# A change to a kernel

A Trainium2 kernel in raw Bass. Each change is traced through the code before it is run; then its result is given, and at the end why.

## The inputs

From the reference program:

~~~python
D_MODEL = 1024
BATCH = 1
SEQ = 512
DEPTH = 1
RET_HEADS = 4
RET_QK_DIM = 128
RET_V_DIM = 256
RET_CHUNK = 128
RET_QK_WIDTH = RET_HEADS * RET_QK_DIM
RET_V_WIDTH = RET_HEADS * RET_V_DIM
ROPE_BASE = 10000.0
SGU_GROUPS = 4
SGU_GROUP_DIM = 256
SGU_CHUNK = 128
SGU_WIDTH = SGU_GROUPS * SGU_GROUP_DIM
IN_WIDTHS = (RET_QK_WIDTH, RET_QK_WIDTH, RET_V_WIDTH, RET_V_WIDTH, SGU_WIDTH, SGU_WIDTH, D_MODEL, D_MODEL)
IN_WIDTH = 7168
IN_SPLITS = (512, 1024, 2048, 3072, 4096, 5120, 6144)
PEER_HEADS = 8
PEER_N_KEYS = 128
PEER_N_EXPERTS = PEER_N_KEYS * PEER_N_KEYS
PEER_KEY_DIM = 256
PEER_HALF = PEER_KEY_DIM // 2
PEER_TOPK = 16
PEER_TOKEN_BLOCK = 128
N_MOD = 6
EPS = 1e-6
_first_inputs = first_inputs
_narrow_inputs = first_inputs
CHUNK = 64
GDN_HEADS = 4
GDN_DK = 128
GDN_DV = 128
CONV_W = 4
GLA_HEADS = 4
GLA_DK = 64
GLA_DV = 128
GLA_RANK = 16
GLA_NORMALIZER = 16.0
HGRN_HEADS = 4
HGRN_EXPAND = 128
HGRN_DV = 128
LB_FLOOR = 1e-30
N_EXPERTS = 16
N_GROUPS = 4
def setup_inputs(seed=0):
    out = dict(first_inputs(seed))
    for name, value in second_inputs(seed + 1).items():
        if name != "x":
            out[name + "_2"] = value
    for name, value in third_inputs(seed + 2).items():
        if name != "x":
            out[name + "_3"] = value
    return out
def setup_inputs(seed=0):
    import zlib
    import numpy as np
    out = dict(_drawn_inputs(seed))
    spreads = {}
    factors = {}
    for name, (base, spread) in spreads.items():
        noise = np.random.default_rng([zlib.crc32(name.encode()), seed]).standard_normal(out[name].shape)
        drawn = base * np.exp(spread * noise) if base else spread * noise
        out[name] = __import__('jax').numpy.asarray(drawn.astype(out[name].dtype))
    for name, factor in factors.items():
        out[name] = (out[name] * factor).astype(out[name].dtype)
    return out
~~~

## The kernel

This version passes the check below. Parts that the changes do not touch are left out, as marked.

~~~python
from collections import namedtuple
from contextlib import ExitStack, contextmanager
from itertools import count
import numpy as np
import concourse.bass as bass
from concourse import mybir
F32 = mybir.dt.float32
U32 = mybir.dt.uint32
F32R = mybir.dt.float32r
ACT = mybir.ActivationFunctionType
ALU = mybir.AluOpType
AX = mybir.AxisListType
P = 128
SEQ = 512
NT = SEQ // P
D = 1024
KD = D // P
BANK = 512
# ... lines 19 to 22 left out
PIECE = KD // 2 * BANK
# ... lines 24 to 28 left out
def stage(nc, name, *signals):
    sems = [nc.alloc_semaphore(f"{name}_{s}") for s in signals]
    clear_retired(nc)
    with nc.Block(no_gpsimd_drain=True) as block:
        yield (block, *sems)
    RETIRED.extend(sems)
# ... lines 35 to 54 left out
    half = cut.shape[1] // 2
# ... lines 56 to 58 left out
        c, half = divmod(core.loaded, 2)
# ... lines 60 to 69 left out
    first = core.taken
# ... lines 71 to 74 left out
    start, core.splits = core.splits, min(end, 2 * len(core.plan))
# ... lines 76 to 80 left out
def split_piece(nc, core, dve, c, half, cols=PIECE):
    if isinstance(c, int):
        if c >= len(core.plan):
            return
        cols = core.plan[c][1][half].shape[1] * core.plan[c][1][half].shape[2]
    dve.wait_ge(core.landed[half], 16 * (c + 1))
    if not isinstance(c, int) or c > 0:
        if half == 0:
            dve.wait_ge(core.used, c)
        else:
            dve.wait_ge(core.products, QUARTERS * c)
    split(nc, dve, core.raw[:, half, 0:cols], core.high[:, half, 0:cols], core.low[:, half, 0:cols]).then_inc(core.split[half], 1)
def cast_piece(nc, core, act, c, half):
    cols = core.plan[c][1][half].shape[1] * core.plan[c][1][half].shape[2]
    act.wait_ge(core.landed[half], 16 * (c + 1))
    if half == 0:
        act.wait_ge(core.used, c)
    else:
        act.wait_ge(core.products, QUARTERS * c)
    return nc.scalar.copy(core.high[:, half, 0:cols], core.raw[:, half, 0:cols])
def low_piece(nc, core, dve, c, half, cast, number):
    cols = core.plan[c][1][half].shape[1] * core.plan[c][1][half].shape[2]
    dve.wait_ge(cast, number)
    nc.vector.tensor_tensor(core.low[:, half, 0:cols], core.raw[:, half, 0:cols], core.high[:, half, 0:cols].bitcast(F32), ALU.subtract).then_inc(core.split[half], 1)
# ... lines 105 to 127 left out
def project(nc, core, name, xT, runs, kt=KD, loads=(), beside=None, aside=None, after=None, deferred=False):
    firsts = [take(core, r[0], r[1]) for r in runs]
    base = firsts[0]
    start = plan_splits(core, 2 * core.taken + (0 if deferred else 1))
    idle = lambda turn, odd: turn - (base + (base % 2 != odd)) // 2 + 1
    bank = lambda odd, t: core.ps[:, 4 * odd + t, :]
# ... lines 134 to 284 left out
    def __init__(self, signals, tables, pe=None, act=None, dve=None, pool=None, loads=()):
        self.signals, self.tables, self.loads = signals, tables, loads
        self.pe, self.act, self.dve, self.pool = pe, act, dve, pool
class Pace:
    def __init__(self, part, eng, sems):
        self.steps, self.done = part(eng, *sems) if part is not None else iter(()), 0
    def until(self, number):
        advance(self.steps, number - self.done)
        self.done = max(self.done, number)
# ... lines 294 to 296 left out
def turning(nc, core, y, yT, pair):
    bank = lambda n: core.ps[:, pair[n // 2 % 2] + n % 2, :]
# ... lines 299 to 308 left out
    def copy(act, t, turned, copied):
        for n in mine(t):
            act.wait_ge(turned, n + 1)
            nc.scalar.copy(yT[0][transposed_bank(KD, n)], view(n)).then_inc(copied, 1)
    def rest(dve, t, copied, cleared):
        for n in mine(t):
            at = transposed_bank(KD, n)
            dve.wait_ge(copied, n + 1)
            nc.vector.tensor_tensor(yT[1][at], view(n), yT[0][at].bitcast(F32), ALU.subtract).then_inc(cleared, 1)
    return turn, copy, rest
PAIRED = [(0, 0), (1, 0), (0, 1), (1, 1), (2, 0), (3, 0), (2, 1), (3, 1)]
def project_along(nc, core, name, xT, runs, banks, side, kt=KD):
    firsts = [take(core, r[0], r[1]) for r in runs]
    chunks = [(first + j, j, run) for run, first in zip(runs, firsts) for j in range(run[1])]
    base = firsts[0]
    start = plan_splits(core, 2 * core.taken + 1)
# ... lines 325 to 332 stand in the diff
                sp.dma_start(dst, src).then_inc(sems[0], 16)
            load_ahead(core, sp, core.splits + 2)
        @block.tensor
        def _(pe):
            pace = Pace(side.pe, pe, sems)
            for i, (c, _, (_, _, layout, _)) in enumerate(chunks):
                for g, (t, half) in enumerate(paired):
                    pace.until(side.tables["pe"][len(paired) * i + g])
                    n = NT * i + t
                    if half == 0 and n >= len(banks):
                        pe.wait_ge(freed, n - len(banks) + 1)
# ... lines 344 to 359 left out
            pace.rest()
        @block.vector
        def _(dve):
# ... lines 363 to 372 stand in the diff
                if c + 1 < core.taken:
                    pace.until(side.tables["dve"][2 * i + 1])
                    split_piece(nc, core, dve, c + 1, 1)
            pace.rest()
# ... lines 377 to 386 stand in the diff
                    pace.until(side.tables["act"][NT * i + t])
                    act.wait_ge(core.products, QUARTERS * c + t + 1)
                    if how[0] == "stash":
                        if stashes >= NT:
                            act.wait_ge(stashed[t], 16 * (stashes // NT))
                        nc.scalar.copy(core.stage_rows[:, t, :], bank(NT * i + t)).then_inc(evacuated, 1)
                        stashes += 1
                        act.wait_ge(evacuated, stashes)
                        act.dma_start(how[1][j][:, t, :], core.stage_rows[:, t, :]).then_inc(stashed[t], 16)
                        act.sem_inc(freed, 1)
                    else:
                        nc.scalar.activation(how[2](t, j), bank(NT * i + t), how[1]).then_inc(freed, 1)
            pace.rest()
            for n in range(NT if stashing else 0):
                act.wait_ge(stashed[n], 16 * (stashes // NT))
        if side.pool is not None:
            @block.gpsimd
            def _(pool):
                Pace(side.pool, pool, sems).rest()
# ... lines 406 to 414 left out
        done = nc.vector.scalar_tensor_tensor(out[:, back:], u[:, 0:SEQ - back], tap(width - 1 - back), out[:, back:], ALU.mult, ALU.add)
# ... lines 416 to 423 left out
def transpose_tile(nc, core, t, nf, src, transposed):
    groups = nf // 4
    for half in range(groups):
        bank = (groups * t + half) % 8
# ... lines 428 to 432 left out
    t, half = divmod(n, nf // 4)
# ... lines 434 to 436 left out
def copy_transposed(nc, core, act, nf, dst, transposed, copied=None):
    for n in range(NT * nf // 4):
        act.wait_ge(transposed, n + 1)
        done = nc.scalar.copy(dst[transposed_bank(nf, n)], transposed_view(core, n))
        if copied is not None:
            done.then_inc(copied, 1)
def rest_of_transposed(nc, core, dve, nf, parts, copied):
    for n in range(NT * nf // 4):
        at = transposed_bank(nf, n)
        dve.wait_ge(copied, n + 1)
        nc.vector.tensor_tensor(parts[1][at], transposed_view(core, n), parts[0][at].bitcast(F32), ALU.subtract)
def transpose(nc, core, name, src, dst, nf=KD):
# ... lines 449 to 459 left out
def row_stats(nc, core, dve, src, mv, width, groups, first=0):
# ... lines 461 to 474 left out
def inverse_root(nc, core, pool, v, eps, ready, done, number=0):
# ... lines 476 to 479 left out
def norm(nc, core, name, src, dst, dstT, eps, rms, gain, shift, rows=()):
# ... lines 481 to 538 left out
def closing(nc, core, name, src, yT, how, x, h, eps, rms, gain, shift, loads=(), rows=()):
    first = take(core, name, 2)
    start = plan_splits(core, 2 * core.taken + 1)
    bank = lambda t, j: core.ps[:, 4 * j + t, :]
# ... lines 543 to 545 left out
    part = lambda t, j: x[:, t, j * BANK:(j + 1) * BANK]
# ... lines 547 to 708 left out
RET_QK_DIM = 128
SGU_GROUPS, SGU_DIM = 4, 256
# ... lines 711 to 817 left out
    signals = ("ada_used", "ada_landed0", "ada_landed1")
    def pool_part(pool, used, *landed):
        for n, (part, k) in enumerate(lines):
# ... lines 821 to 824 left out
        for n, (part, k) in enumerate(lines):
# ... lines 826 to 834 left out
    H = RET_HEADS
    ra, rb, weights = core.row_b[:, 0:512], core.row_b[:, 512:1024], core.tmp
    decay = rot[:, :, 0:SEQ]
# ... lines 838 to 843 left out
    signals = ("rotated", "transposed", "moved", "spread", "cleared", "decay_loaded", "scored", "weighted", "summed", "copied")
# ... lines 845 to 968 left out
    turn, copy, rest = turning(nc, core, y, yT, (4, 6))
    loads = [(core.row_a[:], d["ret_gn_g"][0, :].partition_broadcast(P)), (core.row_b[:], d["norm2_g"][0, :].partition_broadcast(P))]
    part = lambda g: y[:, g // RET_HEADS, (g % RET_HEADS) * RET_DV:(g % RET_HEADS + 1) * RET_DV]
# ... lines 972 to 1013 left out
    turn, copy, rest = turning(nc, core, u, yT, (6, 4))
# ... lines 1015 to 1180 left out
    H, K, Q = UNIT_HEADS, TOPK, UNIT_PICKS
    rows = d["peer_uv"]
    gate2, product_tmp = mod[:, 5, :], mod[:, 4, :]
    first = take(core, "peer_q", UNITS)
# ... lines 1185 to 1648 left out
def gated_heads(nc, core, y, gate, gain, width, before=None):
# ... lines 1650 to 1655 left out
    def dve_part(dve, var_ready, root_ready):
# ... lines 1657 to 1660 left out
        part = lambda g: y[:, g // heads, (g % heads) * width:(g % heads + 1) * width]
# ... lines 1662 to 1675 left out
        if gate is not None:
            for t in range(NT):
                nc.vector.tensor_tensor(y[:, t, :], y[:, t, :], gate[:, t, :], ALU.mult)
    return pool_part, dve_part
def decay_strips(nc, row, edge, minus_col, out):
    for s in range(NT):
        nc.scalar.activation(strip(out, s, 0, P), edge[:, s, :], ACT.Exp, bias=minus_col(s))
        if s < NT - 1:
# ... lines 1684 to 1694 stand in the diff
    row = over(nc, diag, "spread_row", [P, 2, SEQ])
# ... lines 1696 to 1707 stand in the diff
        pe.wait_ge(on.picks, 1)
        for f in range(N):
            pe.wait_ge(on.squared, f + 1)
            mm = nc.tensor.matmul(core.ps[0:N, 0, :], pick[:, f, :], squares[:, f, :], start=f == 0, stop=f == N - 1)
# ... lines 1712 to 1720 left out
        pe.wait_ge(on.unit_scaled, N)
# ... lines 1722 to 1726 left out
        def score(half, n, m):
            h, turn = head(half, n), 4 * half + 2 * n + m
            for s in range(NT):
                if n or m:
                    pe.wait_ge(on.applied, NT * (turn - 1) + s + 1)
                nc.tensor.matmul(core.ps[:, 1 + s, 0:SEQ - s * P], qkvT[:, H + h, s * P:(s + 1) * P],
                                 qkvT[:, (H + h, h)[m], s * P:], start=True, stop=True).then_inc(on.scored, 1)
        for half in range(2):
# ... lines 1735 to 1748 left out
            for level in range(LEVELS):
                turn = 2 * (LEVELS * half + level)
                for g in range(2):
                    pe.wait_ge(on.masked, turn + g + 1)
                    if level:
# ... lines 1754 to 1766 stand in the diff
                    mm.then_inc(on.second, 1)
                    yield
            for t in range(NT):
                if t:
                    pe.wait_ge(on.stored, NT * half + t)
                    for n in range(2):
                        h = head(half, n)
# ... lines 1774 to 1776 left out
                    mm.then_inc(on.gathered, 1)
                yield
                pe.wait_ge(on.sided, NT * half + t + 1)
                for n in range(2):
                    mm = nc.tensor.matmul(core.ps[:, 1, n * P:(n + 1) * P], invT[:, 4 * n + t, :], rhs[:, n, :], start=True, stop=True)
                mm.then_inc(on.solved, 1)
                yield
            pe.wait_ge(on.stored, NT * (half + 1))
            for n in range(2):
# ... lines 1786 to 1790 left out
                mm.then_inc(on.output, 1)
            yield
    def pool_part(pool, *sems):
        on = on_signals(*sems)
# ... lines 1795 to 1803 left out
        for part, spread in enumerate((on.units_spread0, on.units_spread1)):
# ... lines 1805 to 1810 left out
        for s in range(ROW_TILES):
            pool.wait_ge(on.updated, s + 1)
            if s == 2 * LEVELS - 2:
                pool.wait_ge(on.decayed, 2)
                pool.wait_ge(on.masked, 2 * LEVELS)
# ... lines 1816 to 1819 left out
    def act_part(act, *sems):
        on = on_signals(*sems)
        for f in range(N):
            nc.scalar.activation(squares[:, f, :], qkvT[:, f, :], ACT.Square).then_inc(on.squared, 1)
# ... lines 1824 to 1832 left out
        nc.scalar.activation(g_tmp[:], g_tmp[:], ACT.Ln, bias=1.0).then_inc(on.logged, 1)
        yield
        nc.scalar.activation(a_rate[:], a_rate[:], ACT.Exp)
        nc.scalar.activation(beta_row[:], beta_row[:], ACT.Sigmoid)
        act.drain().then_inc(on.rated, 1)
        yield
        for half in range(2):
            for n in range(2):
                act.wait_ge(on.edged, 2 * half + n + 1)
                decay_strips(nc, row[:, n, :], edge, lambda s: cols[:, kind_minus, head(half, n), s:s + 1], attn[:, n])
                act.drain().then_inc(on.decayed, 1)
                yield
            for t in range(NT):
                act.wait_ge(on.solved, NT * half + t + 1)
                nc.scalar.activation(u[:, t, 2 * half * P:(2 * half + 2) * P], core.ps[:, 1, 0:2 * P], ACT.Copy, scale=-1.0).then_inc(on.stored, 1)
                yield
            for n in range(2):
                h = head(half, n)
                act.wait_ge(on.output, 2 * half + n + 1)
                nc.scalar.copy(o[:, :, h * P:(h + 1) * P], core.ps[:, 2 + n, :].rearrange("p (t f) -> p t f", t=NT)).then_inc(on.copied, 1)
            yield
    def dve_part(dve, *sems):
        on = on_signals(*sems)
        def scale_unit(f):
            dve.wait_ge((on.units_spread0, on.units_spread1)[f // H], 16)
            nc.vector.scalar_tensor_tensor(qkvT[:, f, :], qkvT[:, f, :], GDN_DK ** -0.5 if f < H else 1.0, squares[:, f, :], ALU.mult, ALU.mult).then_inc(on.unit_scaled, 1)
        nc.vector.tensor_scalar(g_row[:], g_row[:], 1.0, dt_bias[:], ALU.mult, ALU.add).then_inc(on.shifted, 1)
# ... lines 1860 to 1892 left out
        def make_edge(half, n):
# ... lines 1894 to 1896 left out
            nc.vector.tensor_tensor(edge[:], row[:, n, :].rearrange("p (s t) -> p s t", s=NT),
                                    core.causal[:].unsqueeze(1).to_broadcast([P, NT, P]), ALU.add).then_inc(on.edged, 1)
        def apply_decay(half, n, m):
            dve.wait_ge(on.decayed, 2 * half + n + 1)
            dve.drain()
            dst = (keys, attn)[m]
            for s in range(NT):
                dve.wait_ge(on.scored, NT * (4 * half + 2 * n + m) + s + 1)
                nc.vector.tensor_tensor(strip(dst[:, n, :], s), core.ps[:, 1 + s, 0:SEQ - s * P], strip(attn[:, n, :], s), ALU.mult).then_inc(on.applied, 1)
        def copy_blocks(n):
            dve.drain()
# ... lines 1908 to 1920 stand in the diff
            make_edge(half, 1)
            yield
            copy_blocks(0)
            yield
            apply_decay(half, 0, 1)
            yield
# ... lines 1927 to 1932 stand in the diff
            yield
            apply_decay(half, 1, 1)
            yield
            for level in range(LEVELS):
# ... lines 1937 to 1949 stand in the diff
                    dve.drain().then_inc(on.updated, 1)
                    yield
            for t in range(NT):
                if t:
                    dve.wait_ge(on.gathered, (NT - 1) * half + t)
# ... lines 1955 to 1962 left out
                done.then_inc(on.sided, 1)
                yield
    return Side(signals, DELTA_ORDER, pe_part, act_part, dve_part, pool_part)
def keep_tokens(nc, core, d):
    def pool_part(pool, kept, zeroed):
        pool.dma_start(core.kept_h, core.h[:]).then_inc(kept, 16)
        nc.gpsimd.memset(core.one_row[:], 1.0)
        nc.gpsimd.memset(core.causal[:], 0.0)
        nc.gpsimd.memset(core.tile_row[:], 1.0).then_inc(zeroed, 1)
        pool.wait_ge(zeroed, 1)
        nc.gpsimd.affine_select(out=core.causal[:], in_=core.causal[:], compare_op=ALU.is_ge, fill=-1e30,
                                base=0, pattern=[[1, P]], channel_multiplier=-1)
        nc.gpsimd.memset(core.tile_row[:].rearrange("p (t n) -> p t n", t=NT)[:, :, 0], 0.0)
        pool.wait_ge(kept, 16)
    def dve_part(dve, kept, zeroed):
        yield
    return ("kept", "zeroed"), pool_part, dve_part, None, None
STASHED = ("ag", "bqk", "bv", "cf", "cq", "ci", "bg", "cg")
# ... lines 1981 to 2006 stand in the diff
    HALF = SEQ // 2
    tiles = lambda a: a.rearrange("p (t n) -> p t n", t=NT)
    pairs_of = lambda a, level: a.rearrange("p (b i) -> p b i", i=2 << level)
# ... lines 2010 to 2019 left out
    with buffers(nc, keys=[P, AHEAD, SEQ], queries=[P, AHEAD, HALF], scores=[P, 2, H, SEQ], q_tile=[P, SEQ], far=[P, FAR, P],
                 bias=[P, FAR], cross=[P, H, FAR, P]) as (keys, queries, scores, q_tile, far, bias, cross):
        signals = ("zeroed_keys", "zeroed_scores", "summed", "differed", "raised", "keyed", "scored", "placed", "referred", "raised_far", "far_ready",
# ... lines 2023 to 2053 left out
        def dve_part(dve, loaded, zeroed_keys, zeroed_scores, summed, differed, raised, keyed, scored, placed, referred, raised_far, far_ready,
# ... lines 2055 to 2070 left out
            def place_step(step):
                u, level = steps[step]
                dve.wait_ge(scored, step + 1)
                if step % STEPS == 0:
                    dve.wait_ge(zeroed_scores, min(u + 1, 2))
                    if u >= 2:
                        dve.wait_ge(output, u - 1)
# ... lines 2078 to 2099 left out
            def far_keys(u):
                heads, q, k, cum, last = units[u]
                dve.wait_ge(raised_far, u + 1)
                nc.vector.tensor_tensor(q_tile[:], q_tile[:], q, ALU.mult)
                for n, (s, t) in enumerate(far_pairs):
                    done = nc.vector.tensor_tensor(far[:, n, :], far[:, n, :], k[:, s * P:(s + 1) * P], ALU.mult)
# ... lines 2106 to 2112 stand in the diff
            for step, (u, level) in enumerate(steps):
                spot = step % STEPS
                if step + 2 < len(steps):
# ... lines 2116 to 2125 left out
        def act_part(act, loaded, zeroed_keys, zeroed_scores, summed, differed, raised, keyed, scored, placed, referred, raised_far, far_ready,
# ... lines 2127 to 2146 left out
            def copy_far(u, n, part):
                act.wait_ge(far_scored, 2 * (H * u + n) + part + 1)
                if u:
                    act.wait_ge(output, u)
                mine = far_part(part)
                width = mine.stop - mine.start
                nc.scalar.copy(cross[:, n, mine, :], core.ps[:, far_bank(part), 0:width * P].rearrange("p (n t) -> p n t", n=width)).then_inc(crossed, 1)
            def finish(u):
                act.wait_ge(output, u + 1)
                for n, (_, _, col) in enumerate(units[u][0]):
                    done = nc.scalar.copy(o[:, :, col:col + P], core.ps[:, out_bank(u, n), :].rearrange("p (t f) -> p t f", t=NT))
# ... lines 2158 to 2164 stand in the diff
                    raise_drop(step + 3)
                if spot == 0:
                    raise_far(u)
# ... lines 2168 to 2174 left out
        def pe_part(pe, loaded, zeroed_keys, zeroed_scores, summed, differed, raised, keyed, scored, placed, referred, raised_far, far_ready,
                  far_scored, crossed, output, stored):
            def score(step):
# ... lines 2178 to 2181 left out
                if level == LAST:
                    for t in range(NT):
                        at = slice(t * P, (t + 1) * P)
# ... lines 2185 to 2195 left out
            def apply(u):
# ... lines 2197 to 2199 left out
                for n, (_, _, col) in enumerate(units[u][0]):
                    for t in range(NT):
                        at = slice(t * P, (t + 1) * P)
# ... lines 2203 to 2274 left out
LB, LOG_LB, MINUS_LOG_LB, REST, LOG_REST, EXP, TMP = range(7)
def hgrn_bound(nc, core, k, q, logs, lb, number):
    H = 4
# ... lines 2278 to 2321 left out
    H = 4
# ... lines 2323 to 2369 left out
def branch_features(nc, core, o, gate, gain, share, oT, squash_share, tables, loads, ahead, bound=None):
    heads = GDN_HEADS
    mv = core.mv[:, 0:NT * heads, :]
    bank = lambda t: core.ps[:, 4 + t, :]
    view = lambda t: bank(t).rearrange("p (f t) -> p f t", f=4)
    signals = ("squashed", "var_ready", "root_ready", "normed", "turned", "copied", "come")
# ... lines 2376 to 2412 left out
    def dve_part(dve, loaded, squashed, var_ready, root_ready, normed, turned, copied, come, *more):
        part = lambda g: o[:, g // heads, (g % heads) * P:(g % heads + 1) * P]
# ... lines 2415 to 2422 left out
        for t in range(NT):
# ... lines 2424 to 2427 left out
            nc.vector.tensor_tensor(o[:, t, :], o[:, t, :], gate[:, t, :], ALU.mult).then_inc(normed, 1)
# ... lines 2429 to 2431 left out
        for t in range(NT):
            dve.wait_ge(copied, t + 1)
            at = (slice(None), slice(None), slice(t * P, (t + 1) * P))
# ... lines 2435 to 2439 left out
def second_mixer(nc, core, d):
    with buffers(nc, o=[P, NT, SEQ], gain=[P, P], lr=[16, SEQ]) as (o, gain, lr):
        def close(name, gain_name, gate_name, runs, out_plan, squash_share, ahead=(), bound=None, decay=None):
            with buffers(nc, gate=[P, NT, SEQ], oT=([P, 2, 4, SEQ], F32R)) as (gate, oT):
                lb_load = [bound[1]] if bound is not None else []
                project_along(nc, core, f"{name}_gates", core.hT, runs, (0, 1, 2, 3),
                              branch_features(nc, core, o, gate, gain[:], core.h, two_parts(oT), squash_share, BRANCH_FEATURES if squash_share else GLA_FEATURES if bound is not None else HGRN_FEATURES,
# ... lines 2447 to 2453 stand in the diff
        delta_branch(nc, core, d, lr, o)
        with buffers(nc, masks=[P, LEVELS, P], qkT=[P, 4, SEQ], v=[P, NT, SEQ], w2=[16, 256], b2=[P, 2], logs=[P, 2, SEQ], last=[P, 2, NT]) as (
                masks, qkT, v, w2, b2, logs, last):
            close("gdn", "gdn_norm_2", "ag", [stash("bg"), stash("cg")], "br_a", True,
                  [(qkT[:], core.stash["bqk"]), (v[:], core.stash["bv"]), (w2[:], d["gla_w2_2"][0]), (b2[:], d["gla_b2_c_2"]), (masks[:], d["const_levels"])],
                  decay=lambda gate: gla_decay(nc, core, lr, qkT, w2, b2, logs, last))
            gla_branch(nc, core, o, masks, qkT, v, last, [early("mb")])
        with buffers(nc, masks=[P, LEVELS, P], q=[P, 4, SEQ], logs=[P, 4, SEQ], v=[P, NT, SEQ], k=[P, 4, SEQ], last=[P, 4, NT], lb=[P, 7, 4]) as (
                masks, q, logs, v, k, last, lb):
            inputs = [(logs[:], core.stash["cf"]), (q[:], core.stash["cq"]), (v[:], core.stash["ci"]), (masks[:], d["const_levels"])]
            close("gla", "gla_norm_2", "bg", [share("mb")], "br_b", False, inputs,
                  bound=(hgrn_bound(nc, core, k, q, logs, lb, len(inputs)), (lb[:, TMP, :], d["hgrn_lb_c_2"])),
                  decay=lambda gate: hgrn_decay(nc, core, logs, lb, last, gate))
# ... lines 2467 to 2472 left out
def choose_experts(nc, core, d, combine, chosen):
    first = take(core, "router", 1)
    start = plan_splits(core, 2 * core.taken)
    n = NT * GROUPS
    with buffers(nc, score_row=[EXPERTS, SEQ], score=[P, NT, EXPERTS], sel=[P, NT, EXPERTS], bias=[P, EXPERTS], pair_sums=[P, n, 6], best=[P, n], beats=[P, n, 4, 4],
                 same=[P, n, 4, 4], rank=[P, n, 4], g_rank=[P, n], total=[P, NT], before=[P, 4, 4]) as (
            score_row, score, sel, bias, pair_sums, best, beats, same, rank, g_rank, total, before):
        with stage(nc, "choose", "loaded", "squashed", "turned") as (block, loaded, squashed, turned):
            @block.sync
            def _(sp):
                sp.dma_start(bias[:], d["router_bias_2"].partition_broadcast(P)).then_inc(loaded, 16)
                sp.dma_start(before[:], d["const_before"].partition_broadcast(P)).then_inc(loaded, 16)
# ... lines 2485 to 2551 left out
    with buffers(nc, before=[P, P], resets=[P, NT, EXPERTS], order=[P, NT, EXPERTS], number=[P, EXPERTS], whole=([P, EXPERTS], U32),
                 tiles=[P, EXPERTS], base=[P, EXPERTS], place_f=[P, NT, EXPERTS], mine=[P, NT, EXPERTS], part=[P, NT, EXPERTS],
                 row_f=[P, NT, 2], slot_steps=[P, ROW_TILES], piece_steps=[P, PIECES], reached=[P, ROW_TILES, EXPERTS],
                 owner=[P, ROW_TILES]) as (
            before, resets, order, number, whole, tiles, base, place_f, mine, part, row_f, slot_steps, piece_steps, reached, owner), \
# ... lines 2557 to 2624 left out
RAW_PIECES, CUT_PIECES, ROW_PLACES = 5, 4, 4
# ... lines 2626 to 2980 left out
    turn, copy, rest = turning(nc, core, y, yT, (4, 6))
# ... lines 2982 to 3106 left out
    H = M_HEADS
    dt_row, cs_row, dt_bias, a_rate, s_cols = rates
# ... lines 3109 to 3123 left out
        half = lambda h: slice(h % 2 * M_DQK, (h % 2 + 1) * M_DQK)
# ... lines 3125 to 3146 left out
    H, tiles = S_HEADS, 2 * KD
    dt_row, cs_row, dt_bias, a_rate, cols = rates
# ... lines 3149 to 3199 left out
    first = take(core, "up", FF_CHUNKS)
# ... lines 3201 to 3398 left out
def build(nc, d, out):
    core = Core()
    core.plan, core.loaded, core.taken, core.splits = plan_one(d) + plan_two(d) + plan_three(d), 0, 0, 0
    with ExitStack() as ctx:
        sb = lambda n, s, dt=F32: place(nc, ctx, n, s, dt)
        core.x = sb("x_tokens", [P, NT, D])
        core.h = sb("h_tokens", [P, NT, D])
        core.hT_whole = sb("h_features", [P, 2, KD, SEQ], F32R)
        core.hT = two_parts(core.hT_whole)
        core.raw = sb("ring_raw", [P, 2, PIECE])
        core.high = sb("ring_high", [P, 2, PIECE], F32R)
        core.low = sb("ring_low", [P, 2, PIECE], F32R)
        core.ident = sb("ident", [P, P])
        core.ones = sb("ones", [P, P])
        core.row_a = sb("row_a", [P, D])
        core.row_b = sb("row_b", [P, D])
        core.tmp = sb("evacuation_tmp", [P, NT, BANK])
        core.bn = sb("bn_parts", [P, 32, 6])
        core.mv = sb("mean_var", [P, 32, 2])
        core.minus_half = sb("minus_half", [P, 32, 1])
        core.ps = ctx.enter_context(nc.psum_tensor("psum", [P, 8, BANK], F32))
        sem = lambda n: ctx.enter_context(nc.semaphore(n))
        core.landed = [sem(f"piece_landed{h}") for h in range(2)]
        core.split = [sem(f"piece_split{h}") for h in range(2)]
        core.used = sem("half_used")
        core.products = sem("products")
        with stage(nc, "start", "zeroed") as (block, zeroed):
            @block.gpsimd
            def _(pool):
# ... lines 3428 to 3431 left out
                nc.gpsimd.affine_select(out=core.ident[:], in_=core.ident[:], compare_op=ALU.not_equal, fill=1.0,
                                        base=0, pattern=[[-1, P]], channel_multiplier=1)
        block_one(nc, core, d)
        core.causal = sb("causal", [P, P])
        core.one_row = sb("one_row", [16, SEQ])
        core.tile_row = sb("tile_row", [P, SEQ])
        core.moe_entries = nc.dram_tensor("moe_entries", (ROW_TILES * P, D), F32, kind="Internal").ap()
        core.moe_results = nc.dram_tensor("moe_results", (ROW_TILES * P, D), F32, kind="Internal").ap()
# ... lines 3440 to 3451 left out
def constants():
    half = RET_QK_DIM // 2
    inv = np.float32(10000.0) ** (-np.arange(half, dtype=np.float32) * np.float32(2.0) / np.float32(RET_QK_DIM))
    ang = np.arange(SEQ, dtype=np.float32)[:, None] * inv[None, :]
    tokens = lambda a: np.ascontiguousarray(a.reshape(NT, P, -1).transpose(1, 0, 2)).astype(np.float32)
    gamma = 1.0 - 2.0 ** (-5.0 - np.arange(RET_HEADS, dtype=np.float64))
    lag = np.arange(SEQ)[None, :] - np.arange(P)[:, None]
    decay = np.where(lag[:, None, :] >= 0, gamma[None, :, None] ** np.maximum(lag, 0)[:, None, :], 0.0)
    row = np.arange(P)
# ... lines 3461 to 3467 stand in the diff
def column_tiles(v):
    return np.ascontiguousarray(v.reshape(-1, P).T)
def few_columns(*parts):
    out = np.zeros((D, FEW), np.float32)
# ... lines 3472 to 3518 left out
~~~

## The check

Each version is built for the chip and then run in the instruction-level simulator with its race detector on. The run must end, and the outputs must be finite and agree with the reference within bounds. A version can fail by a data race, a semaphore race, a deadlock, NaN or inf, wrong values, a read of memory that it has not written, or a refusal by the build. The simulator fills memory that was never written with NaN and refuses most reads of bytes that still belong to an earlier tile.

## Change 1, to the kernel above

~~~diff
--- before.py
+++ after.py
@@ -325,8 +325,8 @@
     bank = lambda n: core.ps[:, banks[n % len(banks)], :]
     paired = PAIRED if len(banks) > 1 else [(t, half) for t in range(NT) for half in range(2)]
     stashing = any(run[3][0] == "stash" for run in runs)
-    with stage(nc, name, "freed", *[f"stashed{n}" for n in range(NT if stashing else 0)], "evacuated", "cast", "loaded", *side.signals) as (block, freed, *sems):
-        stashed, evacuated, cast, sems = sems[0:NT if stashing else 0], sems[NT if stashing else 0], sems[(NT if stashing else 0) + 1], sems[(NT if stashing else 0) + 2:]
+    with stage(nc, name, "freed", *[f"stashed{n}" for n in range(NT if stashing else 0)], "evacuated", "loaded", *side.signals) as (block, freed, *sems):
+        stashed, evacuated, sems = sems[0:NT if stashing else 0], sems[NT if stashing else 0], sems[(NT if stashing else 0) + 1:]
         @block.sync
         def _(sp):
             for dst, src in side.loads:
@@ -363,10 +363,7 @@
             pace = Pace(side.dve, dve, sems)
             for n, p in enumerate(range(start, 2 * base + 2)):
                 pace.until(side.tables["first"][n] if "first" in side.tables else 0)
-                if "cast" in side.tables:
-                    low_piece(nc, core, dve, p // 2, p % 2, cast, n + 1)
-                else:
-                    split_piece(nc, core, dve, p // 2, p % 2)
+                split_piece(nc, core, dve, p // 2, p % 2)
             for i, (c, _, _) in enumerate(chunks):
                 pace.until(side.tables["dve"][2 * i])
                 split_piece(nc, core, dve, c + 1, 0)
@@ -377,10 +374,6 @@
         @block.scalar
         def _(act):
             pace = Pace(side.act, act, sems)
-            if "cast" in side.tables:
-                for n, p in enumerate(range(start, 2 * base + 2)):
-                    pace.until(side.tables["cast"][n])
-                    cast_piece(nc, core, act, p // 2, p % 2).then_inc(cast, 1)
             stashes = 0
             for i, (c, j, (_, _, _, how)) in enumerate(chunks):
                 for t in range(NT):
@@ -1684,11 +1677,12 @@
             nc.scalar.activation(strip(out, s, P), row[:, (s + 1) * P:SEQ], ACT.Exp, bias=minus_col(s))
 GDN_HEADS, GDN_DK = 4, 128
 LEVELS = 7
+SMALL, SMALL_LEVELS = 32, 5
 DELTA_ORDER = {"pe": [0, 0, 1, 1, 2, 2, 3, 3, 4, 4, 6, 7, 8, 8, 9, 9, 10, 10, 12, 15, 19, 23, 25, 27, 29, 31, 35, 37, 39, 40, 41, 41,
                       42, 43, 44, 45, 46, 47, 49, 49, 50, 51, 51, 52, 52, 53, 53, 55, 57, 59, 62, 66, 70, 74, 76, 78, 80, 80, 82, 83, 84, 85, 86, 86],
                "dve": [3, 5, 12, 14, 34, 40, 58, 59, 61, 64, 70, 73, 101, 107, 114],
                "act": [2, 3, 4, 4, 5, 6, 6, 6, 6, 6, 6, 6, 6, 6, 7, 7, 9, 9, 12, 12, 13, 13, 13, 13, 13, 13, 13, 13, 13, 14, 15, 15]}
-def delta_scan(nc, core, d, qkvT, beta_row, g_row, g_tmp, dt_bias, a_rate, cols, masks, u, vb, o, keys, attn, edge, diag, rhs):
+def delta_scan(nc, core, d, qkvT, beta_row, g_row, g_tmp, dt_bias, a_rate, cols, masks, small_mask, u, vb, o, keys, attn, edge, diag, rhs):
     H, N = GDN_HEADS, 2 * GDN_HEADS
     squares, scale_row = over(nc, keys, "squares", [P, N, SEQ]), over(nc, edge, "scale_row", [N, SEQ])
     pick = over(nc, rhs, "pick", [P, N, N])
@@ -1696,12 +1690,16 @@
     kind_beta, kind_cum, kind_minus = 0, 1, 2
     inv, invT = (qkvT[:, q:q + 2, :].rearrange("p q (n t) -> p (q n) t", t=P) for q in (2 * H, 2 * H + 2))
     part, prod = (core.tmp[:, q:q + 2, :].rearrange("p q (n t) -> p (q n) t", t=P) for q in (0, 2))
+    small_inv, small_invT, small_part, small_prod = (core.tmp[:, 2 + q // 2, q % 2 * 256:(q % 2 + 1) * 256].rearrange("p (n t) -> p n t", t=SMALL) for q in range(4))
+    small_diag = core.tmp[:, 0, 0:N * SMALL].rearrange("p (n t) -> p n t", t=SMALL)
+    corners = [slice(SMALL * i, SMALL * (i + 1)) for i in range(P // SMALL)]
     bank = lambda kind, g: core.ps[:, 2 * kind + g, :].rearrange("p (n t) -> p n t", n=NT)
+    small_bank = lambda kind, g: core.ps[:, 2 * kind + g, 0:NT * SMALL].rearrange("p (n t) -> p n t", n=NT)
     of = lambda buf, g: buf[:, NT * g:NT * (g + 1), :]
     head = lambda half, n: 2 * half + n
     signals = ("picks", "squared", "unit_summed", "inverted", "rooted", "units_kept", "units_spread0", "units_spread1", "unit_scaled", "shifted", "logged", "rated", "scanned",
                "turned", "valued", "rows_kept", "spread0", "spread1", "edged", "decayed", "scored", "applied", "copied_blocks", "masked", "first", "scaled", "second", "updated",
-               "gathered", "sided", "solved", "stored", "output", "copied")
+               "widened", "gathered", "sided", "solved", "stored", "output", "copied")
     on_signals = namedtuple("DeltaSignals", ("loaded", *signals))
     def pe_part(pe, *sems):
         on = on_signals(*sems)
@@ -1754,13 +1752,29 @@
                         pe.wait_ge(on.updated, turn + g - 1)
                     else:
                         pe.wait_ge(on.applied, 4 * NT * (half + 1))
+                    if level == SMALL_LEVELS:
+                        pe.wait_ge(on.widened, half + 1)
                     for n in range(NT):
-                        mm = nc.tensor.matmul(bank(0, g)[:, n, :], of(part, g)[:, n, :], of(inv, g)[:, n, :], start=True, stop=True)
+                        if level < SMALL_LEVELS:
+                            for at in corners:
+                                mm = nc.tensor.matmul(small_bank(0, g)[at, n, :], small_part[at, NT * g + n, :], small_inv[at, NT * g + n, :],
+                                                      start=True, stop=True, tile_position=(at.start, at.start))
+                        else:
+                            mm = nc.tensor.matmul(bank(0, g)[:, n, :], of(part, g)[:, n, :], of(inv, g)[:, n, :], start=True, stop=True)
                     mm.then_inc(on.first, 1)
                     yield
                 for g in range(2):
                     pe.wait_ge(on.scaled, turn + g + 1)
                     for n in range(NT):
+                        if level < SMALL_LEVELS:
+                            if level:
+                                for at in corners:
+                                    nc.tensor.matmul(small_bank(1, g)[at, n, :], small_invT[at, NT * g + n, :], small_prod[at, NT * g + n, :],
+                                                     start=True, stop=True, tile_position=(at.start, at.start))
+                            for at in corners:
+                                mm = nc.tensor.matmul(small_bank(2, g)[at, n, :], small_prod[at, NT * g + n, :], small_invT[at, NT * g + n, :],
+                                                      start=True, stop=True, tile_position=(at.start, at.start))
+                            continue
                         if level + 1 < LEVELS:
                             nc.tensor.matmul(bank(1, g)[:, n, :], of(invT, g)[:, n, :], of(prod, g)[:, n, :], start=True, stop=True)
                         mm = nc.tensor.matmul(bank(2, g)[:, n, :], of(prod, g)[:, n, :], of(invT, g)[:, n, :], start=True, stop=True)
@@ -1908,13 +1922,22 @@
             for s in range(NT):
                 nc.vector.tensor_copy(diag[:, NT * n + s, :], strip(keys[:, n, :], s, 0, P))
         def mask(level, g):
+            if level < SMALL_LEVELS:
+                nc.vector.tensor_tensor(of(small_part, g), of(small_diag, g), small_mask[:, level, :].unsqueeze(1).to_broadcast([P, NT, SMALL]), ALU.mult).then_inc(on.masked, 1)
+                return
             nc.vector.tensor_tensor(of(part, g), of(diag, g), masks[:, level, :].unsqueeze(1).to_broadcast([P, NT, P]), ALU.mult).then_inc(on.masked, 1)
         for half in range(2):
+            small_beta = lambda g: cols[:, kind_beta, head(half, g), :].unsqueeze(2).to_broadcast([P, NT, SMALL])
             beta = lambda g: cols[:, kind_beta, head(half, g), :].unsqueeze(2).to_broadcast([P, NT, P])
             make_edge(half, 0)
             yield
+            if half:
+                dve.wait_ge(on.solved, NT)
             for unit in (inv, invT):
-                nc.vector.tensor_copy(unit, core.ident[:].unsqueeze(1).to_broadcast([P, 2 * NT, P]))
+                nc.vector.memset(unit, 0.0)
+            for at in corners:
+                for unit in (small_inv, small_invT):
+                    nc.vector.tensor_copy(unit[at], core.ident[at, at].unsqueeze(1).to_broadcast([SMALL, N, SMALL]))
             yield
             apply_decay(half, 0, 0)
             yield
@@ -1927,6 +1950,9 @@
             apply_decay(half, 1, 0)
             yield
             copy_blocks(1)
+            dve.drain()
+            for at in corners:
+                nc.vector.tensor_copy(small_diag[at], diag[at, :, at])
             dve.drain()
             mask(0, 0)
             mask(0, 1)
@@ -1937,13 +1963,27 @@
                 turn = 2 * (LEVELS * half + level)
                 for g in range(2):
                     dve.wait_ge(on.first, turn + g + 1)
-                    nc.vector.tensor_tensor(of(prod, g), bank(0, g), beta(g), ALU.mult).then_inc(on.scaled, 1)
+                    if level < SMALL_LEVELS:
+                        nc.vector.tensor_tensor(of(small_prod, g), small_bank(0, g), small_beta(g), ALU.mult).then_inc(on.scaled, 1)
+                    else:
+                        nc.vector.tensor_tensor(of(prod, g), bank(0, g), beta(g), ALU.mult).then_inc(on.scaled, 1)
                     yield
                 for g in range(2):
                     if level + 1 < LEVELS:
                         mask(level + 1, g)
                     yield
                     dve.wait_ge(on.second, turn + g + 1)
+                    if level < SMALL_LEVELS:
+                        nc.vector.tensor_tensor(of(small_inv, g), of(small_inv, g), small_bank(1, g) if level else of(small_prod, g), ALU.subtract)
+                        nc.vector.tensor_tensor(of(small_invT, g), of(small_invT, g), small_bank(2, g), ALU.subtract)
+                        dve.drain().then_inc(on.updated, 1)
+                        if level == SMALL_LEVELS - 1 and g == 1:
+                            for at in corners:
+                                nc.vector.tensor_copy(inv[at, :, at], small_inv[at])
+                                done = nc.vector.tensor_copy(invT[at, :, at], small_invT[at])
+                            done.then_inc(on.widened, 1)
+                        yield
+                        continue
                     if level + 1 < LEVELS:
                         nc.vector.tensor_tensor(of(inv, g), of(inv, g), bank(1, g), ALU.subtract)
                     nc.vector.tensor_tensor(of(invT, g), of(invT, g), bank(2, g), ALU.subtract)
@@ -1981,26 +2021,26 @@
 def delta_branch(nc, core, d, lr, o):
     H = GDN_HEADS
     with buffers(nc, qkvT=[P, 3 * H, SEQ], beta_row=[H, SEQ], g_row=[H, SEQ], g_tmp=[H, SEQ], dt_bias=[H, 1], a_rate=[H, 1],
-                 cols=[P, 3, H, NT], masks=[P, LEVELS, P]) as (
-            qkvT, beta_row, g_row, g_tmp, dt_bias, a_rate, cols, masks):
+                 cols=[P, 3, H, NT], masks=[P, LEVELS, P], small_mask=[P, SMALL_LEVELS, SMALL]) as (
+            qkvT, beta_row, g_row, g_tmp, dt_bias, a_rate, cols, masks, small_mask):
         u, vb = core.x[:, :, 0:H * P], core.x[:, :, H * P:2 * H * P]
         with buffers(nc, taps=[P, 4, 3 * H]) as (taps,):
             project(nc, core, "delta_in", core.hT, [
                 ("aqkv", 3, "feature", ("conv", taps, None, 4, feature_tiles(qkvT))),
                 ("few", 1, [(0, FEW)], ("act", ACT.Copy, [(0, H, beta_row), (FEW_AT, H, g_row), (2 * FEW_AT, 16, lr)]))],
                     loads=[(taps[:], d["gdn_conv_c_2"]), (dt_bias[:], d["gdn_dt_bias_c_2"]), (a_rate[:], d["gdn_a_log_c_2"]),
-                           (masks[:], d["const_levels"])], aside=keep_tokens(nc, core, d))
+                           (masks[:], d["const_levels"]), (small_mask[:], d["const_small"])], aside=keep_tokens(nc, core, d))
         with buffers(nc, keys=[P, 2, PACKED], attn=[P, 2, PACKED], edge=[P, NT, P], diag=[P, 8, P], rhs=[P, 2, P]) as (
                 keys, attn, edge, diag, rhs):
             stash = lambda name: (name, 1, "token" if name in ("ag", "bv", "ci") else "feature", ("stash", [core.stash[name]]))
             project_along(nc, core, "delta", core.hT, [stash("ag"), ("ma", 2, "token", ("act", ACT.Copy, columns(core.h))), stash("bqk"), stash("bv"),
                                                        stash("cf"), stash("cq"), stash("ci")], (6, 7),
-                          delta_scan(nc, core, d, qkvT, beta_row, g_row, g_tmp, dt_bias, a_rate, cols, masks, u, vb, o, keys, attn, edge, diag, rhs))
+                          delta_scan(nc, core, d, qkvT, beta_row, g_row, g_tmp, dt_bias, a_rate, cols, masks, small_mask, u, vb, o, keys, attn, edge, diag, rhs))
 LAST = LEVELS
 AHEAD = 3
 DROPS = 4
-GLA_ORDER = {"first": [1], "pe": [0, 1, 3, 5, 7, 9, 11, 13], "dve": [16], "act": [4, 8, 12, 16]}
-HGRN_ORDER = {"cast": [1, 2], "first": [3, 6], "pe": [4, 6, 9, 12, 16, 20, 24, 28], "dve": [27], "act": [11, 14, 26, 30]}
+GLA_ORDER = {"first": [3, 5], "pe": [1, 3, 5, 7, 9, 11, 13, 15], "dve": [14, 16], "act": [4, 8, 12, 16]}
+HGRN_ORDER = {"first": [3, 6], "pe": [3, 6, 10, 14, 18, 22, 26, 29], "dve": [27, 32], "act": [11, 15, 27, 31]}
 STEPS = LEVELS + 1
 def channel_decay(nc, core, name, units, v, o, masks, runs, tables, sums=None):
     H = len(units[0][0])
@@ -2106,7 +2146,6 @@
                 done.then_inc(far_ready, 1)
             difference(nc.vector, 0).then_inc(differed, 1)
             difference(nc.vector, 1).then_inc(differed, 1)
-            yield
             key_step(0)
             key_step(1)
             yield
@@ -2158,7 +2197,6 @@
                 done.then_inc(stored, 1)
             for step in range(3):
                 raise_drop(step)
-            yield
             for step, (u, level) in enumerate(steps):
                 spot = step % STEPS
                 if step + 3 < len(steps):
@@ -2447,7 +2485,7 @@
                                               [(gate[:], core.stash[gate_name]), (gain[:], d[gain_name][0, :].partition_broadcast(P))] + lb_load, ahead,
                                               bound[0] if bound is not None else None))
                 project(nc, core, f"{name}_out", two_parts(oT), [(out_plan, 2, "token", ("mul" if squash_share else "mad", columns(core.h), columns(core.x)))], kt=4,
-                        aside=decay(gate) if decay is not None else None, deferred=bound is not None)
+                        aside=decay(gate) if decay is not None else None, deferred=decay is not None)
         stash = lambda name: (name, 1, "token", ("stash", [core.stash[name]]))
         early = lambda name: (name, 1, "token", ("act", ACT.Copy, columns(core.h)))
         share = lambda name: (name, 1, "token", ("act", ACT.Sigmoid, lambda t, j: columns(core.h)(t, 1)))
@@ -3461,7 +3499,8 @@
     levels = [(row[:, None] // (2 * b) == row[None, :] // (2 * b)) & (row[:, None] % (2 * b) < b) & (row[None, :] % (2 * b) >= b)
               for b in (2 ** n for n in range(LEVELS))]
     order = np.arange(MEMBERS)
-    later = {"const_levels": np.stack(levels, 1), "const_before": order[None, :] < order[:, None]}
+    small = np.concatenate([np.stack(levels, 1)[SMALL * i:SMALL * (i + 1), 0:SMALL_LEVELS, SMALL * i:SMALL * (i + 1)] for i in range(P // SMALL)], 0)
+    later = {"const_levels": np.stack(levels, 1), "const_small": small, "const_before": order[None, :] < order[:, None]}
     later = {k: np.ascontiguousarray(v).astype(np.float32) for k, v in later.items()}
     return {**later, "const_cos": tokens(np.cos(ang)), "const_sin": tokens(np.sin(ang)),
             "const_ret_decay": decay.astype(np.float32)}
~~~

### Trace

**Step 1. Hunks.**
- `project_along`: semaphore `cast` goes, and the `sems` slice shifts by one. DVE first pieces use `split_piece`; the ACT cast loop goes.
- `delta_scan`: new views in `core.tmp`, `small_mask`, `corners`, `small_bank`, signal `widened`.
- PE: levels 0-4 become 32x32 matmuls at diagonal tile positions; `widened` is awaited at level 5.
- DVE: `solved` wait, zero memsets, small identities, `small_diag`, small updates, widening copies.
- `delta_branch`: buffer and load of `small_mask`.
- `GLA_ORDER`, `HGRN_ORDER`: new tables. One `yield` goes from each of `dve_part` and `act_part` of `channel_decay`. `deferred` is now true for gdn.
- `constants`: `const_small`.

**Step 2. Semaphore unpacking.** With stashing, `sems` is stashed0..3, evacuated, loaded, then the side signals. The new slice starts at NT+1 = 5, which is `loaded`. Without stashing, index 0 is evacuated and the slice starts at 1. Both fit `DeltaSignals("loaded", ...)`. Both ORDER tables lost `"cast"`, so no printed use of the removed name remains.

**Step 3. Addresses in core.tmp.** Each q row has 512 floats. small_inv = tmp[2,0:256], small_invT = tmp[2,256:512], small_part = tmp[3,0:256], small_prod = tmp[3,256:512], small_diag = tmp[0,0:256]. Each holds 8x32 floats.
- Does `mask(5, 0)` destroy `small_diag` too early? It writes tmp[0] during level 4. The last small_diag reads are mask(4,0) and mask(4,1) in level 3, earlier on DVE with drains between.
- Does level 5 `prod` overwrite small_inv before it is widened? DVE writes it after `on.first` 11. PE issued that after `widened`, which follows the widening copies.
- Level 5 prod g=1 covers small_part and small_prod, whose last PE reads end at second 10, awaited in level 4.
- In half 1, small_inv initialisation overwrites prod of level 6. DVE awaited second 13 and 14 there.

**Step 4. Values.** Level 4 has b=16, so its masks lie inside 32-blocks. The level stack is [128,7,128]; four slices [32,5,32] concatenate to [128,5,32], the buffer's shape. `matmul(small_invT, small_prod)` gives inv·prod, and `matmul(small_prod, small_invT)` gives the transposed update. At level 0 inv is the identity, so subtracting small_prod directly is equal. Widening places the corners over a zeroed unit, leaving the block-diagonal result that level 5 expects.

**Step 5. PE tiles and PSUM.** Operands sit on partitions 32i and outputs on 32i, so (32i, 32i) matches both starts. Could concurrent row tiles collide in one bank? They write different 32-partition quadrants; the Trainium skill's PSUM page reports the measured error for different row tiles in one bank and quadrant, though it also quotes a vendor warning about row tiles per bank. Here row tile i touches only quadrant i. Each matmul has `start=True, stop=True`, so cleared bits damage no open sum. small_bank(1) is not written at level 0 and not read there either.

**Step 6. Same-engine reads on DVE.** small_prod at level 0 is read after `on.second`, which PE reached only after `on.scaled`. small_diag is written after a drain and masked after another. Widening follows `dve.drain()`, and small_inv for g=0 was drained earlier. `widened` rises once per half, and PE waits for half+1. Closed.

**Step 7. The solved wait.** Memsetting invT in half 1 must follow the solve matmuls of half 0: `dve.wait_ge(on.solved, NT)`. inv was last read by level 6 first matmuls, already awaited.

**Step 8. Can the new waits close a cycle with the tables?** DVE yields per half: 9 before levels, 42 in levels, 4 after, so 55; a small level still yields six times. PE yields per half: 28+8+1 plus score steps. The leading yields are partly unseen. The tables fit six leading DVE yields (110+6, past 114), and PE levels starting at 11 and 54 (six score steps, 90 in total).
- First half: PE level 5 g=0 is step 31, in chunk 3. `widened` is DVE step 6+9+30=45, between entries 40 and 58. The split before it needs only chunk 2, ended at PE 27.
- Second half: PE 74 needs `widened` at DVE 100. DVE runs to 101 before waiting for `used`, which PE 74 precedes. It fits.
- The solved wait is DVE step 63. It needs PE 46, reached at group 4 of chunk 4; both pieces of chunk 4 were split at entries 58 and 59.
- PE 45 needs ACT's third store, whose table value 9 comes before ACT awaits chunk 4 products.

No cycle appears under this fit.

**Step 9. Deferred split for gla.** `deferred=decay is not None` makes gdn_out's plan end at 2*taken. The gla stage then starts at 2*base and runs two first pieces, matching `"first": [3, 5]`. The gla close keeps True and the last close keeps False. gla has one chunk, so `"dve"[0]` is used and the second entry stays idle; PE has 8 entries and ACT 4.

**Step 10. GLA pacing.** DVE runs three steps before splitting half 0: the opening, now with keys, and then loop steps 0 and 1. PE runs one step and then needs that split. If loop step 1 calls `place_step(1)`, it waits for `scored` 2. Does PE score two steps before its first yield? The PE loop and the DVE loop body are left out, so this stays open: if only score(0) precedes the first PE yield, both would block. In HGRN, PE runs three steps first and has margin. Its second split, at DVE 6, is needed only by group 2 after PE 10.

**Step 11. ACT with one yield fewer.** Entry 4 now covers raises through step 6, so ACT is ahead of its old place before products for t=0. PE 5 and 7 need earlier raises only, as far as printed.

**Step 12. Space and operands.** small_mask adds 640 bytes per partition; growth is small. DVE memset on SBUF is legal, and its corner copies use one quadrant for source and destination. One extra load joins `loads`, and its counting is left out.

**Step 13. Weighing.** Delta arithmetic, aliases and waits close. The riskiest new access is the level 5 write of prod over small_inv, closed by `pe.wait_ge(on.widened, half + 1)`. The remaining risk is a deadlock in GLA pacing through unseen loops, then a tiling restriction in the build. The printed lines establish no fault, so a pass is forecast.

Verdict before the run: it passes the check (chance of passing: 71 in 100).

### Result

The version passed the check. It also gave the right result on a Trainium2 chip.

## Why change 1 passed

A near version deadlocked:

~~~text
DeadlockException: Deadlock detected!
simulate(): machine quiescent with 6 timeline(s) still parked — deadlock:
  Core 0: DVE waits for ACT, ACT waits for PE, PE waits for DVE.
  The program has branches, so an instruction said to be still to come may never run.
  Core 0: DVE is stuck at I-16145 (TensorTensor, kernel.py:1977): delta_widened_turned (Sem139) is 0 and must be >= 1. ACT I-16502 (TensorCopy, kernel.py:1863) would add 1, but comes 11 instructions after I-16487, where ACT is stuck; 1 more instruction would add to it.
[cut]
~~~

From that version to this one:

~~~diff
--- before.py
+++ after.py
@@ -1700,5 +1700,5 @@
     signals = ("picks", "squared", "unit_summed", "inverted", "rooted", "units_kept", "units_spread0", "units_spread1", "unit_scaled", "shifted", "logged", "rated", "scanned",
                "turned", "valued", "rows_kept", "spread0", "spread1", "edged", "decayed", "scored", "applied", "copied_blocks", "masked", "first", "scaled", "second", "updated",
-               "widened", "widened_turned", "gathered", "sided", "solved", "stored", "output", "copied")
+               "widened", "gathered", "sided", "solved", "stored", "output", "copied")
     on_signals = namedtuple("DeltaSignals", ("loaded", *signals))
     def pe_part(pe, *sems):
@@ -1766,6 +1766,4 @@
                 for g in range(2):
                     pe.wait_ge(on.scaled, turn + g + 1)
-                    if level == SMALL_LEVELS:
-                        pe.wait_ge(on.widened_turned, half + 1)
                     for n in range(NT):
                         if level < SMALL_LEVELS:
@@ -1859,8 +1857,4 @@
                 act.drain().then_inc(on.decayed, 1)
                 yield
-            act.wait_ge(on.updated, 2 * (LEVELS * half + SMALL_LEVELS))
-            for at in corners:
-                done = nc.scalar.copy(invT[at, :, at], small_invT[at])
-            done.then_inc(on.widened_turned, 1)
             for t in range(NT):
                 act.wait_ge(on.solved, NT * half + t + 1)
@@ -1973,6 +1967,4 @@
                         nc.vector.tensor_tensor(of(small_prod, g), small_bank(0, g), small_beta(g), ALU.mult).then_inc(on.scaled, 1)
                     else:
-                        if level == SMALL_LEVELS:
-                            dve.wait_ge(on.widened_turned, half + 1)
                         nc.vector.tensor_tensor(of(prod, g), bank(0, g), beta(g), ALU.mult).then_inc(on.scaled, 1)
                     yield
@@ -1988,5 +1980,6 @@
                         if level == SMALL_LEVELS - 1 and g == 1:
                             for at in corners:
-                                done = nc.vector.tensor_copy(inv[at, :, at], small_inv[at])
+                                nc.vector.tensor_copy(inv[at, :, at], small_inv[at])
+                                done = nc.vector.tensor_copy(invT[at, :, at], small_invT[at])
                             done.then_inc(on.widened, 1)
                         yield
~~~

The fragile place is the hand-over from 32-wide to 128-wide inverses before level 5. DVE copies both, ending with `done = nc.vector.tensor_copy(invT[at, :, at], small_invT[at])` and `done.then_inc(on.widened, 1)`. PE takes `pe.wait_ge(on.widened, half + 1)` before its level 5 matmuls, and DVE overwrites `small_inv` only after the `first` that follows. ACT has no part in it.

In the near version ACT copied `invT` in the step of its first store. By the printed "act" table that step comes at value 7, entry 14 from zero. Entries 12 and 13, still 6, stand before it and wait for the products of chunk 3, t = 0 and t = 1. PE makes those in groups 2 and 3, after `until(35)` and `until(37)`. Under the trace's count, level 5 begins at PE 31 and its second matmuls at PE 33, so `until(35)` already needs `scaled` from DVE. DVE waited at `dve.wait_ge(on.widened_turned, half + 1)`, which ACT had yet to raise. The message shows that ring: `delta_widened_turned` is 0, and the increment comes 11 instructions after ACT's stop. By that count ACT stops at entry 12; this exact entry is an inference, since the message gives only I-16487.

The deciding rule is from the code: an engine issues in order, so a signal placed behind a paced products wait cannot feed the work that makes those products.

The trace in hindsight. The forecast was right. Step 8 decided it: it walked the pacing tables with the new waits and found DVE's widening at step 45 ahead of the split at 58, with PE 31 free to follow. Recounted, its DVE yields per half hold. One statement of step 2 is false: it says that both ORDER tables lost `"cast"`, but the old `GLA_ORDER` had no such key and only `HGRN_ORDER` lost it. The conclusion that no printed use of the name remains still stands. The trace did not name ACT as the engine that must stay out of the widening, although it traced ACT's stores. Step 8 used leading yields inferred from tables. Step 10 left the GLA opening open, and step 11 relied on unprinted loops; the run settles both pacings in the simulator. It also settles that the build takes the diagonal tile positions of step 5, and the stated chip run gave the right result with them.

To carry over. When a paced side computation gains a cross-engine hand-over, find the table entry after which the signalling step runs, and check that no products wait before it needs the work the signal releases.
